# A change to a kernel

A Trainium2 kernel in Tile for eight cores. Each change is traced through the code before it is run; then its result is given, and at the end why.

## The inputs

From the reference program:

~~~python
D_MODEL = 2048
BATCH = 1
SEQ = 256
DEPTH = 1
D_FF = 5632
POOL_WINDOWS = (2, 4, 8, 16)
POOL_GROUPS = 4
POOL_GROUP_DIM = 256
POOL_WIDTH = POOL_GROUPS * POOL_GROUP_DIM
N_HEADS = 16
N_KV_GROUPS = 4
HEADS_PER_GROUP = N_HEADS // N_KV_GROUPS
HEAD_DIM = 128
Q_WIDTH = N_HEADS * HEAD_DIM
KV_WIDTH = N_KV_GROUPS * HEAD_DIM
CMP_BLOCK = 32
CMP_STRIDE = 16
CMP_HIDDEN = 256
SEL_BLOCK = 64
SEL_TOPK = 16
WINDOW = 512
NSA_Q_BLOCK = 64
N_NSA_BRANCHES = 3
FORCE_BONUS = 1000.0
IN_WIDTH = POOL_WIDTH + Q_WIDTH + 6 * KV_WIDTH + N_NSA_BRANCHES * N_HEADS + 2 * D_MODEL
RMS_EPS = 1e-6
kernel_name = 'hybrid_pool_nsa_macaron_block'
_drawn_inputs = setup_float32
def setup_float32(seed: int = 0) -> dict:
    key = jax.random.key(0)
    k = jax.random.split(key, 23)
    L = DEPTH
    f32 = jnp.float32
    def w(kk, shape, fan_in):
        return jax.random.normal(kk, shape, f32) * (fan_in ** -0.5)
    def gain(kk, shape):
        return 1.0 + 0.02 * jax.random.normal(kk, shape, f32)
    return {
        'x': jax.random.normal(k[0], (BATCH, SEQ, D_MODEL), f32),
        'ffn1_norm': gain(k[1], (L, D_MODEL)),
        'ffn1_w_gate': w(k[2], (L, D_MODEL, D_FF), D_MODEL),
        'ffn1_w_up': w(k[3], (L, D_MODEL, D_FF), D_MODEL),
        'ffn1_w_down': w(k[4], (L, D_FF, D_MODEL), D_FF),
        'mix_norm': gain(k[5], (L, D_MODEL)),
        'w_in': w(k[6], (L, D_MODEL, IN_WIDTH), D_MODEL),
        'pool_w': w(k[7], (L, POOL_GROUPS, POOL_GROUP_DIM, POOL_GROUP_DIM), POOL_GROUP_DIM),
        'pool_scale': gain(k[8], (L, POOL_WIDTH)),
        'cmp_pe_k': 0.1 * jax.random.normal(k[9], (L, CMP_BLOCK, HEAD_DIM), f32),
        'cmp_pe_v': 0.1 * jax.random.normal(k[10], (L, CMP_BLOCK, HEAD_DIM), f32),
        'cmp_k_w1': w(k[11], (L, CMP_BLOCK * HEAD_DIM, CMP_HIDDEN), CMP_BLOCK * HEAD_DIM),
        'cmp_k_w2': w(k[12], (L, CMP_HIDDEN, HEAD_DIM), CMP_HIDDEN),
        'cmp_v_w1': w(k[13], (L, CMP_BLOCK * HEAD_DIM, CMP_HIDDEN), CMP_BLOCK * HEAD_DIM),
        'cmp_v_w2': w(k[14], (L, CMP_HIDDEN, HEAD_DIM), CMP_HIDDEN),
        'w_pool_up': w(k[15], (L, POOL_WIDTH, D_MODEL), POOL_WIDTH),
        'w_nsa_up': w(k[16], (L, Q_WIDTH, D_MODEL), Q_WIDTH),
        'w_out': w(k[17], (L, D_MODEL, D_MODEL), D_MODEL),
        'ffn2_norm': gain(k[18], (L, D_MODEL)),
        'ffn2_w_gate': w(k[19], (L, D_MODEL, D_FF), D_MODEL),
        'ffn2_w_up': w(k[20], (L, D_MODEL, D_FF), D_MODEL),
        'ffn2_w_down': w(k[21], (L, D_FF, D_MODEL), D_FF),
        'final_norm': gain(k[22], (D_MODEL,)),
    }
def setup_float32(seed=0):
    import zlib
    import numpy as np
    out = dict(_drawn_inputs(seed))
    spreads = {}
    factors = {'ffn1_norm': 6.281,
     'mix_norm': 5.638,
     'pool_scale': 20.992,
     'cmp_pe_k': 111.962,
     'cmp_pe_v': 109.109,
     'ffn2_norm': 24.939,
     'final_norm': 22.712}
    for name, (base, spread) in spreads.items():
        noise = np.random.default_rng([zlib.crc32(name.encode()), seed]).standard_normal(out[name].shape)
        drawn = base * np.exp(spread * noise) if base else spread * noise
        out[name] = __import__('jax').numpy.asarray(drawn.astype(out[name].dtype))
    for name, factor in factors.items():
        out[name] = (out[name] * factor).astype(out[name].dtype)
    return out
def setup_inputs():
    return {k: jnp.asarray(v).astype(jnp.bfloat16) for k, v in setup_float32(0).items()}
~~~

## The kernel

This version passes the check below. Parts that the changes do not touch are left out, as marked.

~~~python
import ml_dtypes
import numpy as np
from concourse import bass, mybir
from concourse.replica_groups import get_cc_xor_peer_info
BF = mybir.dt.bfloat16
F32 = mybir.dt.float32
ALU = mybir.AluOpType
AF = mybir.ActivationFunctionType
AX = mybir.AxisListType
ET = mybir.EngineType
D = 2048
KT = 16
FF = 704
NEG = -1e30
SCALE = 128 ** -0.5
EPS = 1e-6
WINS = (2, 4, 8, 16)
def input_shard_spec():
    r = ("core_a", "core_b", "hbm")
    return {
        "ffn1_w_gate": (None, None, r),
        "ffn1_w_up": (None, None, r),
# ... lines 23 to 41 left out
    ident = np.eye(128, dtype=np.float32)
# ... lines 43 to 58 left out
def kernel(tc, ins, outs):
    nc = tc.nc
    V, S, P, T = nc.vector, nc.scalar, nc.gpsimd, nc.tensor
# ... lines 62 to 68 left out
    with contextlib.ExitStack() as st:
# ... lines 70 to 72 left out
        pq = st.enter_context(tc.psum_pool(name="pq", bufs=2))
        st.enter_context(tc.manual_schedule())
        def sb(shape, dt, name, tag=None):
            return sp.tile(shape, dt, name=name, tag=tag or name)
        def bank(name, dt=F32):
            return pp.tile([128, 512 if dt == F32 else 1024], dt, name=name, tag="ps")
        def small(name, dt=F32):
            return pq.tile([128, 512 if dt == F32 else 1024], dt, name=name, tag="sm")
        def mm(o, l, r, start, stop):
            return T.matmul(o, l, r, start=start, stop=stop, skip_group_check=True)
        H = (0, 1)
        bufA = [sb([128, 8, 384], BF, f"bufA_{h}") for h in H]
        bufB = [sb([128, 8, 258], BF, f"bufB_{h}") for h in H]
        kvr = [sb([128, 6, 128], BF, f"kvr_{h}") for h in H]
        ppr = [sb([128, 8, 32], F32, f"ppr_{h}") for h in H]
        kcr = [sb([128, 2, 2, 64], BF, f"kcr_{h}") for h in H]
        def view(t, n):
            v = t[:].rearrange("p r f -> p (r f)")[:, :8 * n]
            return v.rearrange("p (r f) -> p r f", r=8)
        rs1 = [view(t, 256) for t in bufA]
        hr1 = [view(t, 258) for t in bufB]
        brc = [view(t, 384) for t in bufA]
        bufC = sb([128, 8, 256], BF, "bufC")
        mrc = [view(bufB[0], 256), view(bufC, 256)]
        hr2 = [view(t, 258) for t in bufA]
        rs2 = [view(t, 256) for t in bufB]
        frc0 = view(bufA[0], 260)
        frc1 = [view(bufA[1], 192), view(bufC, 70)]
        shared = [t[:] for g in (bufA, bufB, kvr, ppr, kcr, [bufC]) for t in g]
        loads = []
        def after(i, j):
            tc.add_manual_dep(
                i.ins, j.ins.name,
                mybir.DependencyInfo(mybir.DependencyClass.Sync, mybir.DependencyReason.DATA),
                reason="load order",
            )
        named = {}
        def load(dst, src, label=None):
            i = nc.sync.dma_start(out=dst, in_=src)
            if label:
                named[label] = i
            size = 1
            for n in dst.shape:
                size *= n
            cost = max(size * 2 / 330e3, 0.36)
            room, j = 5.0 - cost, len(loads)
            while j and loads[j - 1][1] <= room:
                j -= 1
                room -= loads[j][1]
            if j:
                after(i, loads[j - 1][0])
            loads.append((i, cost))
            return i
        const = sb([128, 417], BF, "const")
        xt = sb([128, 2, D], BF, "xt")
        g1r = sb([128, 128], BF, "g1r")
# ... lines 129 to 131 left out
        xv = ins["x"][0].rearrange("(h p) d -> p h d", p=128)
        def load_x(c):
            load(xt[:, :, 512 * c:512 * c + 512], xv[:, :, 512 * c:512 * c + 512])
        def load_gu(wg, wu, nm, tags, between=None):
            tiles = []
            for c in range(4):
                t = wp.tile([128, 4, 2 * FF], BF, name=f"{nm}_{c}", tag=tags[c])
                for a in range(2):
                    if between and (c, a) != (3, 1):
                        between(2 * c + a)
                    r = slice(512 * c + 256 * a, 512 * c + 256 * a + 256)
                    if between and c + a == 0:
                        for k in range(2):
                            load(t[:, k, :FF], wg[0, 128 * k:128 * k + 128, :])
                            load(t[:, k, FF:], wu[0, 128 * k:128 * k + 128, :])
                        continue
                    load(t[:, 2 * a:2 * a + 2, :FF], wg[0, r, :].rearrange("(k p) n -> p k n", p=128), f"{nm}{4 * c + 2 * a}")
                    load(t[:, 2 * a:2 * a + 2, FF:], wu[0, r, :].rearrange("(k p) n -> p k n", p=128), f"{nm}{4 * c + 2 * a + 1}")
                tiles.append(t)
            return tiles
        wdl = wp.tile([128, D], BF, name="wdl", tag="wdl")
        def load_down(wd, nm, tags):
            tiles = []
            for c in range(3):
                t = wp.tile([128, 2 if c < 2 else 1, D], BF, name=f"{nm}_{c}", tag=tags[c])
                for a in range(2):
                    r = 256 * c + 128 * a
                    n = 128 if r < 640 else 64
                    v = t[:, a] if r < 640 else wdl[:]
                    load(v[:n, :1024], wd[0, r:r + n, :1024], f"{nm}{4 * c + 2 * a}")
                    load(v[:n, 1024:], wd[0, r:r + n, 1024:], f"{nm}{4 * c + 2 * a + 1}")
                    tiles.append(v)
            return tiles
        gu1 = load_gu(ins["ffn1_w_gate"], ins["ffn1_w_up"], "gu1", ["ga", "gb", "gc", "gd"], lambda i: load_x({0: 0, 2: 1, 3: 2, 5: 3}[i]) if i in (0, 2, 3, 5) else None)
        xs = sb([128, 2, 256], BF, "xs", tag="kvs_0")
        wd1 = load_down(ins["ffn1_w_down"], "wd1", ["wd_0", "wd_1", "wd_2"])
        gm = sb([128, 2], BF, "gm")
        g2 = sb([128, 2], BF, "g2")
        psc = sb([128, 1], BF, "psc")
        gfin = sb([128, 256], BF, "gfin")
# ... lines 172 to 174 left out
        w1 = wp.tile([128, KT, 512], BF, name="w1", tag="w1")
        wtm = wp.tile([128, KT, 304], BF, name="wtm", tag="wtm")
        w2 = [wp.tile([128, KT, 256], BF, name=f"w2_{i}", tag=("ga", "gb")[i]) for i in range(2)]
        win = ins["w_in"][0]
        def load_in(dst, c0, off, n, kk, label=None):
            src = win[1024 * kk:1024 * kk + 1024, bass.ds(off, n)] if not isinstance(off, int) else \
                win[1024 * kk:1024 * kk + 1024, off:off + n]
            load(dst[:, 8 * kk:8 * kk + 8, c0:c0 + n], src.rearrange("(k p) n -> p k n", p=128), label)
# ... lines 183 to 189 left out
        cw1 = wp.tile([128, 2, 4, 256], BF, name="cw1", tag="cw1")
        cw2 = wp.tile([128, 2, 2, 128], BF, name="cw2", tag="cw2")
        pw = wp.tile([128, 2, 128], BF, name="pw", tag="pw")
        wpu = wp.tile([128, 8, 256], BF, name="wpu", tag="wd_2")
        wnu = wp.tile([128, KT, 256], BF, name="wnu", tag="wd_0")
        wo = wp.tile([128, KT, 256], BF, name="wo", tag="wd_1")
        def load_w2(i):
            for k in H:
                load_in(w2[i], 0, 6192 + 2048 * i + 256 * pid, 256, k, f"w2{i}{k}")
        def load_quarter(t, nm, a):
            load(t[:, 4 * a:4 * a + 4], ins[nm][0, 512 * a:512 * a + 512].rearrange("(k p) n -> p k n", p=128), f"{nm}{a}")
# ... lines 201 to 207 left out
        for i, nm in enumerate(("k", "v")):
            load(cw2[:, i], ins[f"cmp_{nm}_w2"][0].rearrange("(k p) n -> p k n", p=128), f"cw2{i}")
        load(pw[:], ins["pool_w"][0, 0].rearrange("(k p) n -> p k n", p=128))
        load_w2(1)
        for a in range(2):
            load(wpu[:, 4 * a:4 * a + 4], ins["w_pool_up"][0, 512 * a:512 * a + 512].rearrange("(k p) n -> p k n", p=128), f"wpu{a}")
        for a in range(4):
            load_quarter(wnu, "w_nsa_up", a)
        for a in range(4):
            load_quarter(wo, "w_out", a)
        gu2 = load_gu(ins["ffn2_w_gate"], ins["ffn2_w_up"], "gu2", ["w1", "gc", "gd", "ga"])
        ident = const[:, 0:128]
        maskb = const[:, 128:384]
        maska = const[:, 256:384]
        maskc = (const[:, 384:400], const[:, 400:416])
        mean = const[:, 416:417]
        zz = sb([128, 512], BF, "zz", tag="pr")
        V.memset(zz[:], 0.0)
        wps = small("wps")
        for _ in range(6):
            mm(wps[:], zz[:, :128], zz[:], True, True)
        identf = sb([128, 128], F32, "identf")
        V.tensor_copy(out=identf[:], in_=ident)
        onesf = sb([128, 128], F32, "onesf")
        V.memset(onesf[:], 1.0)
        mhalf = sb([128, 1], F32, "mhalf")
        V.memset(mhalf[:], -0.5)
        def tofloat(src, n, name):
            t = sb([128, n], F32, name)
            V.tensor_copy(out=t[:], in_=src)
            return t
# ... lines 239 to 241 left out
        cc = st.enter_context(
            tc.collective(replica_groups=[list(range(8))], shared_outs=shared, sems=24)
        )
        sems = iter(cc.sems)
        unread, sent = [], []
        def done_sem():
            if not unread:
                unread.append(next(sems))
            return unread[0]
        def bcast(dst, src, **kw):
            s = next(sems)
            done = done_sem()
            inc = cc.remote_dma_broadcast_einops(dst.bitcast(F32), src.bitcast(F32), remote_sem=s, local_sem=done, **kw)
            cc.wait_inc(s, inc, acquire=[dst])
            unread.append(src)
        def sources_read():
            done, srcs = unread[0], unread[1:]
            inc = P.remote_dma_broadcast_local_sem_inc * len(srcs) + 16 * (len(sent) // 2)
            srcs += sent
            sent.clear()
            cc.wait_inc(done, inc, acquire_for_writing=srcs, block_collective=True)
            unread.clear()
        mark = sb([128, 128], BF, "mark")
        def release(label):
            after(named[label], P.memset(mark[:], 0.0))
        def allgather(dst, src):
            bcast(dst, src, repeat="R p f -> S p R f")
        def alltoall(dst, src):
            bcast(dst, src, rearrange="R p S f -> S p R f")
        def quad_exchange(h):
# ... lines 272 to 274 left out
            for arm in tc.SwitchCoreId([ET.Pool], n=128):
# ... lines 276 to 296 left out
                cc.remote_dma_fused(out_, local_sem=done)
            cc.wait_inc(s, 16, acquire=[dst[:], kcr[h][:]])
            sent.append(src[:])
            sent.append(kvp[h][:])
        def rms_cols(ssq, name):
            b = sb([128, 1], F32, name + "_b")
            P.tensor_tensor(out=b[:], in0=ssq, in1=mhalf[:], op=ALU.pow)
            return b
        def rms_bcast(rstd, dst, name):
            dg = sb([128, 128], F32, name + "_dg")
            V.tensor_scalar(out=dg[:], in0=identf[:], scalar1=rstd[:, 0:1], scalar2=None, op0=ALU.mult)
            ps = small(name + "_ps")
            T.matmul(ps[:, :128], onesf[:], dg[:], start=True, stop=True)
            V.tensor_copy(out=dst, in_=ps[:, :128])
        def bc(ap, n, w):
            return ap.unsqueeze(1).to_broadcast([128, n, w])
        def joint(tiles, nm):
            t = wp.tile([128, KT, 128], BF, name=nm, tag="joint")
            def part(k0, n, eng):
                eng(
                    out=t[:, k0:k0 + n, :].rearrange("p k (a c) -> p k a c", a=2),
                    in_=tiles[k0 // 4][:, k0 % 4:k0 % 4 + n].rearrange("p k (a c) -> p k a c", a=2)[:, :, :, 640:704],
                )
            return t, part
        def wcol(tiles, k, i):
            kind, j = i
            if kind == "x":
                return j[:, k, :]
            t = tiles[k // 4][:, k % 4, :]
            if kind == "g":
                return t[:, 128 * j:128 * j + 128]
            return t[:, FF + 128 * j:FF + 128 * j + 128]
# ... lines 329 to 335 left out
        V.memset(warm[:], 0.0)
        S.activation(out=warm[:], in_=warm[:], func=AF.Silu)
        g1f = sb([128, KT], F32, "g1f")
        agrp = nc.scalar.partition_id() // 2
        small_loads = [
            (gm[:], ins["mix_norm"][0].rearrange("(k p) -> p k", p=128)),
            (g2[:], ins["ffn2_norm"][0].rearrange("(k p) -> p k", p=128)),
            (psc[:], ins["pool_scale"][0].rearrange("(k p) -> p k", p=128)),
            (gfin[:], ins["final_norm"][:].partition_broadcast(128)),
            (pek[:4, 0, :], ins["cmp_pe_k"][0]),
            (pek[:4, 1, :], ins["cmp_pe_v"][0]),
            (pmat[:], pool_d[bass.ds(agrp, 1)].rearrange("a p f -> p (a f)")),
        ]
        def xchunk(c):
            if c == 0:
                gps = small("g1p")
                T.matmul(gps[:, :KT], g1r[:], ident[:, :KT], start=True, stop=True)
                V.tensor_copy(out=g1f[:], in_=gps[:, :KT])
            ps = small(f"xtp{c}", BF)
            for j in range(4):
                k = 4 * c + j
                for h in H:
                    T.transpose(ps[:, 256 * j + 128 * h:256 * j + 128 * h + 128], xt[:, h, 128 * k:128 * k + 128], ident)
            for j in range(4):
                k = 4 * c + j
                if j % 2 == 0:
                    V.tensor_scalar(out=xT[:, k, :], in0=ps[:, 256 * j:256 * j + 256], scalar1=g1f[:, k:k + 1], scalar2=None, op0=ALU.mult)
                else:
                    S.activation(out=xT[:, k, :], in_=ps[:, 256 * j:256 * j + 256], func=AF.Copy, scale=g1f[:, k:k + 1])
            if c < 3:
                xsquare(c + 1)
        def xsquare(c):
            for h in H:
                S.activation(out=junk[:], in_=xt[:, h, 512 * c:512 * c + 512], func=AF.Square, scale=D ** -0.5, accum_out=ssx[:, h, c:c + 1])
        order1 = [0, 1, 2, 3, 4, 5]
        banks = {i: bank(f"f1_{i}") for i in order1}
        def f1mm(i, k):
            b = banks[i]
            if i < 5:
                mm(b[:, :256], wcol(gu1, k, ("g", i)), xT[:, k, :], k == 0, k == KT - 1)
                mm(b[:, 256:], wcol(gu1, k, ("u", i)), xT[:, k, :], False, k == KT - 1)
            else:
                mm(b[:, :256], wcol(gu1, k, ("x", jt1)), xT[:, k, :], k == 0, k == KT - 1)
        gsi = {}
        def f1scale(i):
# ... lines 381 to 386 left out
            else:
                V.tensor_tensor(out=gs[:64, 0, :], in0=banks[i][:64, :256], in1=rbc1[:64], op=ALU.mult)
                S.activation(out=si[:64], in_=gs[:64, 0, :], func=AF.Silu)
                V.tensor_tensor(out=gs[:64, 1, :], in0=banks[i][64:128, :256], in1=rbc1[64:128], op=ALU.mult)
        def f1prod(i):
            gs, si = gsi[i]
            n = 128 if i < 5 else 64
            V.tensor_tensor(out=hid1[:n, i, :], in0=gs[:n, 1, :], in1=si[:n], op=ALU.mult)
# ... lines 395 to 397 left out
        for c in range(3):
            for a in range(2):
                jpart1(4 * c + 2 * a, 2, P.tensor_copy)
                for k in range(4 * c + 2 * a, 4 * c + 2 * a + 2):
                    for i in order1:
                        f1mm(i, k)
                    if k == (2 if c == 0 else 4 * c + 1):
                        xchunk(c + 1)
                for _ in range(1 + (c + a == 0)):
                    o, i = small_loads.pop(0)
                    nc.scalar.dma_start(out=o, in_=i)
        ssq = sb([128, 2], F32, "ssq")
        V.tensor_reduce(out=ssq[:], in_=ssx[:], axis=AX.X, op=ALU.add)
        rbc1 = sb([128, 256], F32, "rbc1", tag="pps_0")
        rxa = sb([128, 2], F32, "rxa")
        V.tensor_scalar(out=rxa[:], in0=ssq[:], scalar1=EPS, scalar2=None, op0=ALU.add)
        rx = sb([128, 2], F32, "rx")
        P.tensor_tensor(out=rx[:], in0=rxa[:], in1=mhalf[:].to_broadcast([128, 2]), op=ALU.pow)
        for a in range(2):
            jpart1(12 + 2 * a, 2, P.tensor_copy)
        P.tensor_scalar(out=halfi[:], in0=ident, scalar1=0.5, scalar2=None, op0=ALU.mult)
        rxd = sb([128, 256], F32, "rxd", tag="sum_b")
        for h in H:
# ... lines 421 to 434 left out
        V.tensor_copy(out=xs[:], in_=xt[:, :, bass.ds(256 * vpid, 256)])
        gmf = tofloat(gm[:], 2, "gmf")
        g2f = tofloat(g2[:], 2, "g2f")
        pscf = tofloat(psc[:], 1, "pscf")
        yp1 = sb([128, 2, KT, 128], BF, "yp1", tag="xT")
        def d1mm(ps, j, m, k, h, first, last):
            mm(ps[:, 128 * j:128 * j + 128], wd1[k][:, 128 * m:128 * m + 128], hid1[:, k, 128 * h:128 * h + 128], first, last)
        def d1evict(h, b, ps, eng):
            eng(out=yp1[:, h, 4 * b:4 * b + 4, :].rearrange("p a b -> p (a b)"), in_=ps[:])
# ... lines 444 to 475 left out
        def send1(h):
            alltoall(rs1[h], yp1[:, h].rearrange("p (s m) f -> p s (m f)", s=8))
        def sum8(src, name):
            a = sb([128, 4, 256], BF, name + "_a", tag="sum_a")
            V.tensor_tensor(out=a[:], in0=src[:, 0:4, :], in1=src[:, 4:8, :], op=ALU.add)
            b = sb([128, 2, 256], F32, name + "_b", tag="sum_b")
            V.tensor_tensor(out=b[:], in0=a[:, 0:2, :], in1=a[:, 2:4, :], op=ALU.add)
            c = sb([128, 256], F32, name + "_c", tag="sum_c")
            V.tensor_tensor(out=c[:], in0=b[:, 0, :], in1=b[:, 1, :], op=ALU.add)
            return c
        def share_a(hT, gf, name):
            pay = sb([128, 258], BF, name + "_pay")
            sq = sb([128, 2, 128], BF, name + "_sq")
            S.activation(out=sq[:], in_=hT[:], func=AF.Square)
            for m in range(2):
                V.tensor_scalar(out=pay[:, 128 * m:128 * m + 128], in0=hT[:, m, :], scalar1=gf[:, m:m + 1], scalar2=None, op0=ALU.mult)
            return pay, sq
        def share_b(ps_, dst, name):
            pay, sq = ps_
            ps = small(name + "_ss")
            for m in range(2):
                mm(ps[:, 0:1], sq[:, m, :], mean, m == 0, m == 1)
            V.tensor_scalar(out=pay[:, 256:258].bitcast(F32), in0=ps[:, 0:1], scalar1=EPS / 8, scalar2=None, op0=ALU.add)
            allgather(dst, pay[:])
        h1T = [sb([128, 2, 128], F32, f"h1T_{h}") for h in H]
        h2T = [sb([128, 2, 128], F32, f"h2T_{h}") for h in H]
        def resid1(h):
            c = sum8(rs1[h], f"s1_{h}")
            V.scalar_tensor_tensor(out=h1T[h][:], in0=c[:].rearrange("p (a b) -> p a b", a=2), scalar=0.5, in1=xrT[:, :, 128 * h:128 * h + 128], op0=ALU.mult, op1=ALU.add)
            return share_a(h1T[h], gmf, f"sh1_{h}")
        def resid1_pe(h):
            ps = small(f"s1_{h}")
            o = ps[:, :256]
            for r in range(8):
                mm(o, halfi[:], rs1[h][:, r, :], r == 0, False)
            mm(o.rearrange("p (a b) -> p a b", a=2), ident, xrT[:, :, 128 * h:128 * h + 128], False, True)
            v = o.rearrange("p (a b) -> p a b", a=2)
            r = share_a(v, gmf, f"sh1_{h}")
            S.copy(out=h1T[h][:], in_=v)
            return r
        def norm_a(src, name):
            q = sb([128, 1], F32, name + "_q")
            V.tensor_reduce(out=q[:], in_=src.bitcast(F32)[:, :, 128:129].rearrange("p r o -> p o r"), axis=AX.X, op=ALU.add)
            rt = rms_cols(q[:], name)
            dg = sb([128, 128], F32, name + "_dg")
            V.tensor_scalar(out=dg[:], in0=identf[:], scalar1=rt[:, 0:1], scalar2=None, op0=ALU.mult)
            return rt, dg
        def norm_b(ra, name):
            rt, dg = ra
            rb = sb([128, 128], F32, name + "_bc")
            ps = small(name + "_ps")
            T.matmul(ps[:, :128], onesf[:], dg[:], start=True, stop=True)
            S.copy(out=rb[:], in_=ps[:, :128])
            return rt, rb
        def kslice(t, k):
            return t[:, k // 2, 128 * (k % 2):128 * (k % 2) + 128]
# ... lines 532 to 535 left out
        def resid_x():
            psx = small("xrp", BF)
            for m in range(2):
                for h in H:
                    T.transpose(psx[:, 256 * m + 128 * h:256 * m + 128 * h + 128], xs[:, h, 128 * m:128 * m + 128], ident)
            V.tensor_copy(out=xrT[:].rearrange("p a b -> p (a b)"), in_=psx[:, :512])
# ... lines 542 to 545 left out
        S.activation(out=warm[:], in_=warm[:], func=AF.Exp)
# ... lines 547 to 551 left out
        tg = [sb([128, 512], BF, f"tg_{h}") for h in H]
        pj1bank = {}
        def pj1(h, ms=(2, 3, 0, 1)):
            if ms[0] == 2:
                pj1bank[h] = bank(f"pj1_{h}")
            ps = pj1bank[h]
            for m in ms:
                for k in range(KT):
                    mm(ps[:, 128 * m:128 * m + 128], w1[:, k, 128 * m:128 * m + 128], kslice(hr1[h], k), k == 0, k == KT - 1)
            return ps
        def pj1_out(h, ps):
            rt, rb = nrm1[h]
            p3 = ps[:].rearrange("p (a b) -> p a b", a=4)
            V.tensor_tensor(out=kvs[h][:, 0:256].rearrange("p (a b) -> p a b", a=2), in0=p3[:, 2:4], in1=bc(rb[:], 2, 128), op=ALU.mult)
        def pj1_kvp(h, ps):
            rt, rb = nrm1[h]
            p3 = ps[:].rearrange("p (a b) -> p a b", a=4)
            for g in range(2):
                V.tensor_tensor(
                    out=kvp[h][:, :, 32 * g:32 * g + 32].rearrange("p k (c q) -> p k c q", q=4),
                    in0=p3[:, 2 + g].rearrange("p (c k q) -> p k c q", c=8, k=4),
                    in1=rb[:].rearrange("p (c k q) -> p k c q", c=8, k=4), op=ALU.mult)
        def pj1_q(h, ps):
            rt, rb = nrm1[h]
            p3 = ps[:].rearrange("p (a b) -> p a b", a=4)
            V.tensor_tensor(out=qT[h][:], in0=p3[:, 0:2], in1=bc(rb[:], 2, 128), op=ALU.mult)
        pjtbank = {}
        def pjt_mm(h, k0, k1):
            if k0 == 0:
                pjtbank[h] = bank(f"pjt_{h}")
            for k in range(k0, k1):
                mm(pjtbank[h][:, :304], kslice(hr1[h], k), wtm[:, k, :], k == 0, k == KT - 1)
        def pjt_out(h):
            rt, rb = nrm1[h]
            ps2 = pjtbank[h]
            S.activation(out=kvs[h][:, 256:512], in_=ps2[:, 0:256], func=AF.Copy, scale=rt[:, 0:1])
            quad_exchange(h)
        def gates(h):
            rt, rb = nrm1[h]
            ps2 = pjtbank[h]
            rh = sb([128, 1], F32, f"rth_{h}")
            V.tensor_scalar(out=rh[:], in0=rt[:], scalar1=0.5, scalar2=None, op0=ALU.mult)
            gt = sb([128, 48], F32, f"gt_{h}")
            S.activation(out=gt[:], in_=ps2[:, 256:304], func=AF.Tanh, scale=rh[:, 0:1])
            V.tensor_scalar(out=gsel[h][:], in0=gt[:].rearrange("p (b n) -> p b n", b=3)[:, :, bass.ds(2 * vpid, 2)], scalar1=0.5, scalar2=0.5, op0=ALU.mult, op1=ALU.add)
        pj2bank = {}
        def pj2(h, m, k0=0, k1=KT):
            a = m // 2
            if m % 2 == 0 and k0 == 0:
                pj2bank[h, a] = bank(f"pj2_{h}{a}")
            ps = pj2bank[h, a]
            for k in range(k0, k1):
                mm(ps[:, 128 * (m % 2):128 * (m % 2) + 128], w2[a][:, k, 128 * (m % 2):128 * (m % 2) + 128], kslice(hr1[h], k), k == 0, k == KT - 1)
        def pj2_out(h, a):
            rt, rb = nrm1[h]
            gl = sb([128, 2, 128], F32, f"gl_{h}{a}", tag=f"gs1_{a}")
            V.tensor_tensor(out=gl[:], in0=pj2bank[h, a][:, :256].rearrange("p (a b) -> p a b", a=2), in1=bc(rb[:], 2, 128), op=ALU.mult)
            S.activation(out=tg[h][:, 256 * a:256 * a + 256], in_=gl[:].rearrange("p a b -> p (a b)"), func=AF.Tanh, scale=0.5)
        att = [{}, {}]
        HX = sb([128, 4, 16], F32, "HX")
        HB = sb([128, 4, 128], BF, "HB")
        P.memset(HB[:], 0.0)
        pcs = [sb([128, 2, 128], BF, f"pc_{h}") for h in H]
        for h in H:
            P.memset(pcs[h][:], 0.0)
        bpay = [sb([128, 384], BF, f"bpay_{h}") for h in H]
        def cmp1(h):
            cmp1_x(h)
            cmp1_mm(h)
        def cmp1_x(h):
            cx = att[h]["cx"] = sb([128, 2, 32, 4], BF, f"cx_{h}", tag="cx")
            for i in range(2):
                V.tensor_tensor(out=cx[:, i], in0=kcr[h][:, i].rearrange("p a (c q) -> p (a c) q", q=4), in1=bc(peT[:, i, :], 32, 4), op=ALU.add)
        def cmp1_mm(h):
            cx = att[h]["cx"]
            ps = small(f"cp_{h}")
            for i in range(2):
                for m in range(2):
                    o = ps[:, 32 * (2 * i + m):32 * (2 * i + m) + 32]
                    for q in range(4):
                        mm(o, cw1[:, i, q, 128 * m:128 * m + 128], cx[:, i, :, q], q == 0, q == 3)
            pps = sb([128, 4, 2, 32], F32, f"pps_{h}")
            src = ps[:, :128].rearrange("p (b g c) -> p g b c", b=4, g=4)
            V.tensor_copy(out=pps[:, :, 0, :].rearrange("p g (b c) -> p g b c", b=4), in_=src)
            S.copy(out=pps[:, :, 1, :].rearrange("p g (b c) -> p g b c", b=4), in_=src)
            alltoall(ppr[h][:], pps[:].rearrange("p g s f -> p (g s) f"))
        hsum = [sb([128, 2, 32], F32, f"hsum_{h}") for h in H]
        def poolmix(h):
            ps = small(f"pm_{h}")
            for j in range(2):
                o = ps[:, 128 * j:128 * j + 128]
                if h == 0:
                    mm(o, kvr[0][:, 4 + j], pmat[:, 0:128], True, True)
                else:
                    mm(o, kvr[0][:, 4 + j], pmat[:, 128:256], True, False)
                    mm(o, kvr[1][:, 4 + j], pmat[:, 256:384], False, True)
            pl = sb([128, 2, 128], BF, f"pl_{h}")
            S.copy(out=pl[:].rearrange("p a b -> p (a b)"), in_=ps[:, :256])
            return pl
        def poolmix_b(h, pl):
            ps2 = small(f"pa_{h}")
            for j in range(2):
                mm(ps2[:, :128], pw[:, j, :], pl[:, j, :], j == 0, j == 1)
            S.activation(out=bpay[h][:, 256:384], in_=ps2[:, :128], func=AF.Copy, scale=pscf[:, 0:1])
        def cmp2a(h):
            n = 7 if h == 0 else 15
            V.tensor_reduce(out=hsum[h][:], in_=ppr[h][:].rearrange("p (s r) f -> p s f r", s=2), axis=AX.X, op=ALU.add)
            a = [hsum[h][:, s_].rearrange("p (g c) -> p g c", g=4) for s_ in range(2)]
            if h == 0:
                V.tensor_tensor(out=HX[:, :, 0:7], in0=a[0][:, :, 0:7], in1=a[1][:, :, 1:8], op=ALU.add)
                lo = 0
            else:
                pa = hsum[0][:, 0].rearrange("p (g c) -> p g c", g=4)
                V.tensor_tensor(out=HX[:, :, 7:8], in0=pa[:, :, 7:8], in1=a[1][:, :, 0:1], op=ALU.add)
                V.tensor_tensor(out=HX[:, :, 8:15], in0=a[0][:, :, 0:7], in1=a[1][:, :, 1:8], op=ALU.add)
                lo = 7
            th = sb([128, 4, 16], F32, f"th_{h}")
            S.activation(out=th[:, :, lo:n], in_=HX[:, :, lo:n], func=AF.Tanh, scale=0.5)
            att[h]["hb"] = th, lo, n
            att[h]["c2n"] = n
        def cmp2hb(h):
            th, lo, n = att[h]["hb"]
            V.scalar_tensor_tensor(out=HB[:, :, lo:n], in0=th[:, :, lo:n], scalar=1.0, in1=HX[:, :, lo:n], op0=ALU.add, op1=ALU.mult)
# ... lines 675 to 685 left out
        def attn_s(h, b):
            a = att[h]
            if b == 0:
                a["mx"] = sb([128, 4], F32, f"mx_{h}")
                a["sview"] = []
            if h == 0:
                sbk = bank("sc0")
                s4 = sbk[:].rearrange("p (a b) -> p a b", a=4)
                for b in range(2):
                    for e in range(2):
                        mm(s4[:, 2 * b + e], qT[0][:, e, :], kvr[0][:, b], b + e == 0, False)
                mm(s4, ident, bc(maska, 4, 128), False, True)
                a["sview"] = [s4[:, j] for j in range(4)]
                return s4
            sbk = bank(f"sc1{b}")
            s2 = sbk[:].rearrange("p (a b) -> p a b", a=2)
            for e in range(2):
                for kb in range(2):
                    mm(s2[:, e, 128 * kb:128 * kb + 128], qT[1][:, e, :], kvr[kb][:, b], e + kb == 0, False)
            mm(s2, ident, bc(maskb, 2, 256), False, True)
            a["sview"] += [s2[:, 0], s2[:, 1]]
            return s2
        def attn_mx(h, b, sv):
            o = att[h]["mx"][:] if h == 0 else att[h]["mx"][:, 2 * b:2 * b + 2]
            V.tensor_reduce(out=o, in_=sv, axis=AX.X, op=ALU.max)
# ... lines 711 to 731 left out
        def diag(cd):
            cf, dg = cd
            for j in range(4):
                if j < 2:
                    V.tensor_scalar(out=dg[:, j, :], in0=ident, scalar1=cf[:, j:j + 1], scalar2=None, op0=ALU.mult)
                else:
                    S.activation(out=dg[:, j, :], in_=ident, func=AF.Copy, scale=cf[:, j:j + 1])
            return dg
        def attn_e(h, js=None):
            a = att[h]
            w = 128 * (h + 1)
            if not js or js[0] == 0:
                a["pr"] = sb([128, 4, w], BF, f"pr_{h}", tag="pr")
            a["sm"] = exps(h, a["sview"], a["mx"], [a["pr"][:, j, :] for j in range(4)], "s", js, a.get("sm"))
        def attn_e2(h):
            a = att[h]
            a["cd"] = coef(h, a["sm"], gsel[h][:, 1:3].rearrange("p a b -> p (a b)"), "s", 4)
        def attn_c1(h):
            a = att[h]
            a["n"], a["kc"], a["vc"] = cmp2b(h, a["c2n"])
        def attn_c(h):
            a = att[h]
            n, kc = a["n"], a["kc"]
            cb = small(f"scc_{h}")
            c2 = cb[:, :2 * n].rearrange("p (a b) -> p a b", a=2)
            for e in range(2):
                mm(c2[:, e], qT[h][:, e, :], kc[:, 0:n], e == 0, False)
            mm(c2, ident, bc(maskc[h][:, 0:n], 2, n), False, True)
            mx = sb([128, 2], F32, f"mxc_{h}")
            V.tensor_reduce(out=mx[:], in_=c2, axis=AX.X, op=ALU.max)
            a["c2"] = c2, mx
        def attn_ce(h):
            a = att[h]
            n = a["n"]
            c2, mx = a["c2"]
            pc = a["pc"] = pcs[h]
            a["smc"] = exps(h, [c2[:, e] for e in range(2)], mx, [pc[:, e, 0:n] for e in range(2)], "c")
        def attn_c2(h):
            a = att[h]
            a["dgc"] = coef(h, a["smc"], gsel[h][:, 0], "c", 2)
        def attn_p(h):
            a = att[h]
            nk = h + 1
            pr, dg = a["pr"], a["dg"]
            a["pt"] = sb([128, 4 * nk, 128], BF, f"pt_{h}", tag="sum_a")
            a["ptb"] = []
            for b in range(nk):
                ps = bank(f"pt_{h}{b}")
                for j in range(4):
                    mm(ps[:, 128 * j:128 * j + 128], pr[:, j, 128 * b:128 * b + 128], dg[:, j, :], j == 0, True)
                a["ptb"].append(ps)
        def attn_pe(h, b, eng):
            a = att[h]
            eng(out=a["pt"][:, 4 * b:4 * b + 4, :].rearrange("p a b -> p (a b)"), in_=a["ptb"][b][:])
        def attn_pc(h):
            a = att[h]
            n = a["n"]
            ps = small(f"ptc_{h}")
            for e in range(2):
                mm(ps[:, 128 * e:128 * e + 128], a["pc"][:, e, :], a["dgc"][:, e, :], e == 0, True)
            pct = a["pct"] = sb([128, 256], BF, f"pct_{h}")
            S.copy(out=pct[:], in_=ps[:, :256])
        def attn_o(h):
            nk = h + 1
            po = att[h]["po"] = bank(f"po_{h}")
            for e in range(2):
                for b in range(2):
                    for kb in range(nk):
                        mm(po[:, 128 * e:128 * e + 128], kvr[kb][:, 2 + b], att[h]["pt"][:, 4 * kb + 2 * b + e, :], e + b + kb == 0, False)
        def attn_oc(h):
            a = att[h]
            n, po = a["n"], a["po"]
            for e in range(2):
                mm(po[:, 128 * e:128 * e + 128], a["vc"][:], a["pct"][:, 128 * e:128 * e + 128], False, True)
            V.tensor_copy(out=bpay[h][:, 0:256], in_=po[:, :256])
            allgather(brc[h], bpay[h][:])
        upbank = {}
        def up(h):
            up_a(h)
            up_a_out(h)
            up_b(h)
            up_out(h)
        def up_a(h):
            ps = bank(f"upa_{h}")
            for j in range(2):
                for r in range(8):
                    mm(ps[:, 128 * j:128 * j + 128], wpu[:, r, 128 * j:128 * j + 128], brc[h][:, r, 256:384], r == 0, r == 7)
            upbank[h] = [ps]
        def up_a_out(h):
            t = sb([128, 2, 256], F32, f"mg_{h}", tag="sum_b")
            V.scalar_tensor_tensor(out=t[:, 0], in0=tg[h][:, 0:256], scalar=1.0, in1=upbank[h][0][:, :256], op0=ALU.add, op1=ALU.mult)
            upbank[h] = bank(f"up_{h}"), t
        def up_b(h, k0=0, k1=KT):
            ps = upbank[h][0]
            for j in range(2):
                for k in range(k0, k1):
                    mm(ps[:, 128 * j:128 * j + 128], wnu[:, k, 128 * j:128 * j + 128], kslice(brc[h], k), k == 0 and (j == 0 or k1 == KT), k == KT - 1)
        def up_out(h):
            up_out_a(h)
            up_out_b(h)
        def up_out_a(h):
            ps, t = upbank[h]
            V.scalar_tensor_tensor(out=t[:, 1], in0=tg[h][:, 256:512], scalar=1.0, in1=ps[:, :256], op0=ALU.add, op1=ALU.mult)
        def up_out_b(h):
            ps, t = upbank[h]
            mp = sb([128, 256], BF, f"mp_{h}")
            V.tensor_tensor(out=mp[:], in0=t[:, 0], in1=t[:, 1], op=ALU.add)
            allgather(mrc[h], mp[:])
        h2tok = [sb([128, 256], F32, f"h2tok_{h}") for h in H]
        def wout_mm(h, ps, j0, j1):
            if ps is None:
                ps = bank(f"wo_{h}")
            for j, k in [(j, k) for j in range(2) for k in range(KT)][j0:j1]:
                mm(ps[:, 128 * j:128 * j + 128], wo[:, k, 128 * j:128 * j + 128], kslice(mrc[h], k), k == 0, k == KT - 1)
            return ps
        def wout_fin(h, ps):
            V.scalar_tensor_tensor(out=h2T[h][:], in0=ps[:, :256].rearrange("p (a b) -> p a b", a=2), scalar=0.5, in1=h1T[h][:], op0=ALU.mult, op1=ALU.add)
            return share_a(h2T[h], g2f, f"sh2_{h}")
        def wout(h):
            return wout_fin(h, wout_mm(h, None, 0, 32))
        def wout_tok(h):
            pt = small(f"h2t_{h}")
            for j in range(2):
                T.transpose(pt[:, 128 * j:128 * j + 128], h2T[h][:, j, :], identf[:])
            S.copy(out=h2tok[h][:], in_=pt[:, :256])
        hid2 = [hid1[:, :, 128 * h:128 * h + 128] for h in H]
        jt2, jpart2 = joint(gu2, "jt2")
        nrm2 = [None, None]
        def ffn2_part(h, b, ps, k0, k1):
            if b < 2:
                tl = [("g", 2 * b), ("g", 2 * b + 1), ("u", 2 * b), ("u", 2 * b + 1)]
            else:
                tl = [("x", jt2), ("g", 4), ("u", 4)]
            for m, i in enumerate(tl):
                for k in range(k0, k1):
                    first = k == 0 and (m == 0 or k1 == KT)
                    mm(ps[:, 128 * m:128 * m + 128], wcol(gu2, k, i), kslice(hr2[h], k), first, k == KT - 1)
        def ffn2_mm(h, b):
            ps = bank(f"f2_{h}{b}")
            ffn2_part(h, b, ps, 0, KT)
            return ps
# ... lines 873 to 892 left out
        PC = ((0, 192), (192, 64))
# ... lines 894 to 910 left out
            def ev(i):
                b, s0, s1 = blk[i]
                eng = S.copy if i in (0, 2, 4) else V.tensor_copy
                o = pss[i][:, 64 * s0:64 * s1]
                if h == 0:
                    eng(out=y[:, 512 * b + 64 * s0:512 * b + 64 * s1], in_=o)
                else:
                    dst = yv[0][:, :, 64 * b:64 * b + 64] if b < 3 else yv[1][:, s0:s1]
                    eng(out=dst, in_=o.rearrange("p (s f) -> p s f", f=64))
# ... lines 920 to 974 left out
            def store(q, r0, r1):
                q.dma_start(out=rows[:, r0:r1], in_=ob[:, r0:r1])
            def vscale(r0, r1):
                for t, o, n in parts:
                    V.tensor_scalar(out=ob[:, r0:r1, o:o + n], in0=t[:, r0:r1, 0:n], scalar1=rt[:, 0:1], scalar2=None, op0=ALU.mult)
# ... lines 980 to 987 left out
        def nrm1a(h):
            nrm1[h] = norm_a(hr1[h], f"n1_{h}")
        def nrm1b(h):
            nrm1[h] = norm_b(nrm1[h], f"n1_{h}")
        nrm1a(0)
        pay1 = resid1(1)
        p1 = pj1(0)
# ... lines 995 to 1007 left out
        for i in range(2):
            T.matmul(pps_[:, 4 * i:4 * i + 4], pek[:, i, :], ident[:, :4], start=True, stop=True)
        V.tensor_copy(out=peT[:].rearrange("p a b -> p (a b)"), in_=pps_[:, :8])
        nrm1a(1)
        pj2(0, 0)
        pj2(0, 1, 0, 10)
        pj1(1, (2, 3))
        nrm1b(1)
        pj2(0, 1, 10, 16)
        cmp1_x(0)
        sv = attn_s(0, 0)
        cmp1_mm(0)
        release("w_nsa_up0")
        attn_mx(0, 0, sv)
        pl = poolmix(0)
        pj2_out(0, 0)
        attn_e(0)
        p1 = pj1(1, (0, 1))
        cmp2a(0)
        attn_e2(0)
        cmp2hb(0)
        att[0]["dg"] = diag(att[0]["cd"])
        pj1_out(1, p1)
        pjt_mm(1, 0, 12)
        attn_c1(0)
        pjt_mm(1, 12, KT)
        attn_c(0)
        pj1_kvp(1, p1)
        pjt_out(1)
        release("w_out1")
        attn_ce(0)
        attn_p(0)
        attn_pe(0, 0, V.tensor_copy)
        attn_c2(0)
        pj1_q(1, p1)
        poolmix_b(0, pl)
        pj2(0, 2)
        attn_o(0)
        pj2(0, 3, 0, 8)
        attn_pc(0)
        pj2(0, 3, 8, 12)
        attn_oc(0)
        release("w_out3")
        gates(1)
        pj2(0, 3, 12, 16)
        todo = [(m, k) for m in range(4) for k in range(KT)]
        def fill(n):
            for m, k in todo[:n]:
                pj2(1, m, k, k + 1)
            del todo[:n]
        fill(13)
        cmp1_x(1)
        sv0 = attn_s(1, 0)
        attn_mx(1, 0, sv0)
        cmp1_mm(1)
        release("gu21")
        sv1 = attn_s(1, 1)
        attn_mx(1, 1, sv1)
        pl = poolmix(1)
        attn_e(1)
        pj2_out(0, 1)
        fill(10)
        up_a(0)
        up_a_out(0)
        up_b(0, 0, 8)
        cmp2a(1)
        attn_e2(1)
        att[1]["dg"] = diag(att[1]["cd"])
        cmp2hb(1)
        up_b(0, 8, 16)
        up_out_a(0)
        attn_c1(1)
        attn_p(1)
        fill(2)
        attn_c(1)
        attn_pe(1, 1, S.copy)
        attn_ce(1)
        attn_pe(1, 0, V.tensor_copy)
        up_out_b(0)
        release("gu25")
        fill(12)
        attn_o(1)
        poolmix_b(1, pl)
        attn_c2(1)
        fill(8)
        attn_pc(1)
        fill(6)
        attn_oc(1)
        release("gu25")
        fill(9)
        pj2_out(1, 0)
        jpart2(0, 4, V.tensor_copy)
        S.activation(out=warm[:], in_=warm[:], func=AF.Silu)
        w0 = wout(0)
        fill(64)
        share_b(w0, hr2[0], "sh2_0")
        release("gu27")
        wout_tok(0)
        pj2_out(1, 1)
        up(1)
        release("gu29")
        nrm2[0] = norm_a(hr2[0], "n2_0")
        jpart2(4, 4, V.tensor_copy)
        f = [bank(f"f2_0{b}") for b in range(3)]
        for b in range(3):
            ffn2_part(0, b, f[b], 0, 4)
        nrm2[0] = norm_b(nrm2[0], "n2_0")
        ffn2_part(0, 0, f[0], 4, 8)
        w1_ = wout(1)
        ffn2_part(0, 1, f[1], 4, 8)
        ffn2_part(0, 2, f[2], 4, 8)
        share_b(w1_, hr2[1], "sh2_1")
        wout_tok(1)
        jpart2(8, 4, V.tensor_copy)
        for b in range(3):
# ... lines 1123 to 1138 left out
        S.activation(out=warm2[:], in_=warm2[:], func=AF.Sqrt)
# ... lines 1140 to 1145 left out
~~~

## The check

Each version is built for the chip and then run in the instruction-level simulator with its race detector on. The run must end, and the outputs must be finite and agree with the reference within bounds. A version can fail by a data race, a semaphore race, a deadlock, NaN or inf, wrong values, a read of memory that it has not written, or a refusal by the build. The simulator fills memory that was never written with NaN and refuses most reads of bytes that still belong to an earlier tile. Tile gives a tile its slot at its first write; tiles of one tag take their slots in the order in which the code first writes them, while other ready work may be reordered; a deadlock over slots is found when the kernel is built.

## Change 1, to the kernel above

~~~diff
--- before.py
+++ after.py
@@ -81,7 +81,7 @@
         def mm(o, l, r, start, stop):
             return T.matmul(o, l, r, start=start, stop=stop, skip_group_check=True)
         H = (0, 1)
-        bufA = [sb([128, 8, 384], BF, f"bufA_{h}") for h in H]
+        bufA = [sb([128, 8, 260], BF, f"bufA_{h}") for h in H]
         bufB = [sb([128, 8, 258], BF, f"bufB_{h}") for h in H]
         kvr = [sb([128, 6, 128], BF, f"kvr_{h}") for h in H]
         ppr = [sb([128, 8, 32], F32, f"ppr_{h}") for h in H]
@@ -91,14 +91,15 @@
             return v.rearrange("p (r f) -> p r f", r=8)
         rs1 = [view(t, 256) for t in bufA]
         hr1 = [view(t, 258) for t in bufB]
-        brc = [view(t, 384) for t in bufA]
+        brc = [view(t, 256) for t in bufA]
+        plr = [sb([128, 8, 128], BF, f"plr_{h}") for h in H]
         bufC = sb([128, 8, 256], BF, "bufC")
         mrc = [view(bufB[0], 256), view(bufC, 256)]
         hr2 = [view(t, 258) for t in bufA]
         rs2 = [view(t, 256) for t in bufB]
         frc0 = view(bufA[0], 260)
         frc1 = [view(bufA[1], 192), view(bufC, 70)]
-        shared = [t[:] for g in (bufA, bufB, kvr, ppr, kcr, [bufC]) for t in g]
+        shared = [t[:] for g in (bufA, bufB, kvr, ppr, kcr, plr, [bufC]) for t in g]
         loads = []
         def after(i, j):
             tc.add_manual_dep(
@@ -162,7 +163,7 @@
                     load(v[:n, 1024:], wd[0, r:r + n, 1024:], f"{nm}{4 * c + 2 * a + 1}")
                     tiles.append(v)
             return tiles
-        gu1 = load_gu(ins["ffn1_w_gate"], ins["ffn1_w_up"], "gu1", ["ga", "gb", "gc", "gd"], lambda i: load_x({0: 0, 2: 1, 3: 2, 5: 3}[i]) if i in (0, 2, 3, 5) else None)
+        gu1 = load_gu(ins["ffn1_w_gate"], ins["ffn1_w_up"], "gu1", ["ga", "gb", "gc", "gd"], lambda i: load_x({0: 0, 1: 1, 3: 2, 5: 3}[i]) if i in (0, 1, 3, 5) else None)
         xs = sb([128, 2, 256], BF, "xs", tag="kvs_0")
         wd1 = load_down(ins["ffn1_w_down"], "wd1", ["wd_0", "wd_1", "wd_2"])
         gm = sb([128, 2], BF, "gm")
@@ -224,7 +225,7 @@
         zz = sb([128, 512], BF, "zz", tag="pr")
         V.memset(zz[:], 0.0)
         wps = small("wps")
-        for _ in range(6):
+        for _ in range(7):
             mm(wps[:], zz[:, :128], zz[:], True, True)
         identf = sb([128, 128], F32, "identf")
         V.tensor_copy(out=identf[:], in_=ident)
@@ -347,15 +348,18 @@
             (pmat[:], pool_d[bass.ds(agrp, 1)].rearrange("a p f -> p (a f)")),
         ]
         def xchunk(c):
-            if c == 0:
-                gps = small("g1p")
-                T.matmul(gps[:, :KT], g1r[:], ident[:, :KT], start=True, stop=True)
-                V.tensor_copy(out=g1f[:], in_=gps[:, :KT])
             ps = small(f"xtp{c}", BF)
             for j in range(4):
                 k = 4 * c + j
                 for h in H:
                     T.transpose(ps[:, 256 * j + 128 * h:256 * j + 128 * h + 128], xt[:, h, 128 * k:128 * k + 128], ident)
+                if k == 1:
+                    gps = small("g1p")
+                    T.matmul(gps[:, :KT], g1r[:], ident[:, :KT], start=True, stop=True)
+                    V.tensor_copy(out=g1f[:], in_=gps[:, :KT])
+            if c == 0:
+                for _ in range(2):
+                    mm(wps[:, :256], zz[:, :128], zz[:, :256], True, True)
             for j in range(4):
                 k = 4 * c + j
                 if j % 2 == 0:
@@ -401,7 +405,7 @@
                 for k in range(4 * c + 2 * a, 4 * c + 2 * a + 2):
                     for i in order1:
                         f1mm(i, k)
-                    if k == (2 if c == 0 else 4 * c + 1):
+                    if k == 4 * c + 1:
                         xchunk(c + 1)
                 for _ in range(1 + (c + a == 0)):
                     o, i = small_loads.pop(0)
@@ -614,7 +618,8 @@
         pcs = [sb([128, 2, 128], BF, f"pc_{h}") for h in H]
         for h in H:
             P.memset(pcs[h][:], 0.0)
-        bpay = [sb([128, 384], BF, f"bpay_{h}") for h in H]
+        bpay = [sb([128, 256], BF, f"bpay_{h}") for h in H]
+        ppay = [sb([128, 128], BF, f"ppay_{h}") for h in H]
         def cmp1(h):
             cmp1_x(h)
             cmp1_mm(h)
@@ -652,7 +657,8 @@
             ps2 = small(f"pa_{h}")
             for j in range(2):
                 mm(ps2[:, :128], pw[:, j, :], pl[:, j, :], j == 0, j == 1)
-            S.activation(out=bpay[h][:, 256:384], in_=ps2[:, :128], func=AF.Copy, scale=pscf[:, 0:1])
+            S.activation(out=ppay[h][:], in_=ps2[:, :128], func=AF.Copy, scale=pscf[:, 0:1])
+            allgather(plr[h][:], ppay[h][:])
         def cmp2a(h):
             n = 7 if h == 0 else 15
             V.tensor_reduce(out=hsum[h][:], in_=ppr[h][:].rearrange("p (s r) f -> p s f r", s=2), axis=AX.X, op=ALU.add)
@@ -803,7 +809,7 @@
             n, po = a["n"], a["po"]
             for e in range(2):
                 mm(po[:, 128 * e:128 * e + 128], a["vc"][:], a["pct"][:, 128 * e:128 * e + 128], False, True)
-            V.tensor_copy(out=bpay[h][:, 0:256], in_=po[:, :256])
+            V.tensor_copy(out=bpay[h][:], in_=po[:, :256])
             allgather(brc[h], bpay[h][:])
         upbank = {}
         def up(h):
@@ -815,13 +821,16 @@
             ps = bank(f"upa_{h}")
             for j in range(2):
                 for r in range(8):
-                    mm(ps[:, 128 * j:128 * j + 128], wpu[:, r, 128 * j:128 * j + 128], brc[h][:, r, 256:384], r == 0, r == 7)
+                    mm(ps[:, 128 * j:128 * j + 128], wpu[:, r, 128 * j:128 * j + 128], plr[h][:, r, :], r == 0, r == 7)
             upbank[h] = [ps]
+            att[h]["upa"] = ps
         def up_a_out(h):
             t = sb([128, 2, 256], F32, f"mg_{h}", tag="sum_b")
-            V.scalar_tensor_tensor(out=t[:, 0], in0=tg[h][:, 0:256], scalar=1.0, in1=upbank[h][0][:, :256], op0=ALU.add, op1=ALU.mult)
-            upbank[h] = bank(f"up_{h}"), t
+            V.scalar_tensor_tensor(out=t[:, 0], in0=tg[h][:, 0:256], scalar=1.0, in1=att[h]["upa"][:, :256], op0=ALU.add, op1=ALU.mult)
+            att[h]["mg"] = t
         def up_b(h, k0=0, k1=KT):
+            if k0 == 0:
+                upbank[h] = [bank(f"up_{h}")]
             ps = upbank[h][0]
             for j in range(2):
                 for k in range(k0, k1):
@@ -830,12 +839,12 @@
             up_out_a(h)
             up_out_b(h)
         def up_out_a(h):
-            ps, t = upbank[h]
+            ps, t = upbank[h][0], att[h]["mg"]
             V.scalar_tensor_tensor(out=t[:, 1], in0=tg[h][:, 256:512], scalar=1.0, in1=ps[:, :256], op0=ALU.add, op1=ALU.mult)
         def up_out_b(h):
-            ps, t = upbank[h]
+            t = att[h]["mg"]
             mp = sb([128, 256], BF, f"mp_{h}")
-            V.tensor_tensor(out=mp[:], in0=t[:, 0], in1=t[:, 1], op=ALU.add)
+            (V if h else P).tensor_tensor(out=mp[:], in0=t[:, 0], in1=t[:, 1], op=ALU.add)
             allgather(mrc[h], mp[:])
         h2tok = [sb([128, 256], F32, f"h2tok_{h}") for h in H]
         def wout_mm(h, ps, j0, j1):
@@ -1021,8 +1030,11 @@
         attn_mx(0, 0, sv)
         pl = poolmix(0)
         pj2_out(0, 0)
+        pj1(1, (0,))
+        poolmix_b(0, pl)
+        release("w_nsa_up1")
+        p1 = pj1(1, (1,))
         attn_e(0)
-        p1 = pj1(1, (0, 1))
         cmp2a(0)
         attn_e2(0)
         cmp2hb(0)
@@ -1034,48 +1046,50 @@
         attn_c(0)
         pj1_kvp(1, p1)
         pjt_out(1)
-        release("w_out1")
+        release("w_out0")
         attn_ce(0)
         attn_p(0)
         attn_pe(0, 0, V.tensor_copy)
         attn_c2(0)
         pj1_q(1, p1)
-        poolmix_b(0, pl)
         pj2(0, 2)
         attn_o(0)
         pj2(0, 3, 0, 8)
         attn_pc(0)
-        pj2(0, 3, 8, 12)
+        pj2(0, 3, 8, 14)
         attn_oc(0)
         release("w_out3")
         gates(1)
-        pj2(0, 3, 12, 16)
+        pj2(0, 3, 14, 16)
         todo = [(m, k) for m in range(4) for k in range(KT)]
         def fill(n):
             for m, k in todo[:n]:
                 pj2(1, m, k, k + 1)
             del todo[:n]
-        fill(13)
+        up_a(0)
+        fill(3)
         cmp1_x(1)
+        pj2_out(0, 1)
         sv0 = attn_s(1, 0)
         attn_mx(1, 0, sv0)
         cmp1_mm(1)
-        release("gu21")
+        release("gu20")
         sv1 = attn_s(1, 1)
         attn_mx(1, 1, sv1)
         pl = poolmix(1)
+        up_b(0, 0, 6)
+        poolmix_b(1, pl)
+        release("gu21")
         attn_e(1)
-        pj2_out(0, 1)
-        fill(10)
-        up_a(0)
         up_a_out(0)
-        up_b(0, 0, 8)
+        up_b(0, 6, 16)
         cmp2a(1)
+        up_out(0)
+        release("gu22")
         attn_e2(1)
+        cmp2hb(1)
         att[1]["dg"] = diag(att[1]["cd"])
-        cmp2hb(1)
-        up_b(0, 8, 16)
-        up_out_a(0)
+        fill(16)
         attn_c1(1)
         attn_p(1)
         fill(2)
@@ -1083,29 +1097,30 @@
         attn_pe(1, 1, S.copy)
         attn_ce(1)
         attn_pe(1, 0, V.tensor_copy)
-        up_out_b(0)
-        release("gu25")
         fill(12)
         attn_o(1)
-        poolmix_b(1, pl)
         attn_c2(1)
         fill(8)
+        w0ps = wout_mm(0, None, 0, 4)
         attn_pc(1)
-        fill(6)
+        w0ps = wout_mm(0, w0ps, 4, 10)
         attn_oc(1)
-        release("gu25")
-        fill(9)
-        pj2_out(1, 0)
+        release("gu24")
         jpart2(0, 4, V.tensor_copy)
         S.activation(out=warm[:], in_=warm[:], func=AF.Silu)
-        w0 = wout(0)
+        w0 = wout_fin(0, wout_mm(0, w0ps, 10, 32))
+        fill(16)
+        pj2_out(1, 0)
+        share_b(w0, hr2[0], "sh2_0")
+        release("gu25")
+        up_a(1)
+        wout_tok(0)
         fill(64)
-        share_b(w0, hr2[0], "sh2_0")
+        pj2_out(1, 1)
+        up_a_out(1)
+        up_b(1)
+        up_out(1)
         release("gu27")
-        wout_tok(0)
-        pj2_out(1, 1)
-        up(1)
-        release("gu29")
         nrm2[0] = norm_a(hr2[0], "n2_0")
         jpart2(4, 4, V.tensor_copy)
         f = [bank(f"f2_0{b}") for b in range(3)]
~~~

### Trace

1. Hunks, in order.
- `bufA` goes from 384 to 260 columns; `brc` becomes a 256-column view. New `plr_0/1` are [128, 8, 128] BF and join `shared`.
- x chunk 1 loads at slot 1 instead of 2.
- `wps` takes 7 matmuls at the start.
- `xchunk`: `g1p` moves behind the k==1 transposes. Two more `wps` matmuls follow when c==0. This touches tag "sm", 2 slots.
- `xchunk(1)` runs at k==1.
- `bpay` shrinks to 256 and `ppay` is new. `poolmix_b` now gathers `plr`, taking two more semaphores.
- `up_a` reads `plr`. `upa` and `mg` live in `att`, and the `up_` bank is made in `up_b`. `up_out_b(0)` runs on GpSimd.
- The main sequence is reordered, with new release labels, fill counts and a split `wout_mm(0)`.

2. Views of `bufA`. A row holds 8*260 = 2080 elements. `rs1` and `brc` take 2048, `hr2` 2064, `frc0` 2080 and `frc1[0]` 1536. The largest fills the buffer exactly. The SBUF change per partition is -2*8*124*2 = -3968, +2*8*128*2 = +4096, -512 and +512, so +128 bytes. The total cannot be formed.

3. x loads. `between` is called with 0..6, and {0, 1, 3, 5} covers all four chunks. `xchunk(1)` at k==1 fills xT for k 4..7 before `f1mm(i, 4)`. `xsquare(2)` follows it with chunk 2 loaded. Every chunk is written before it is read.

4. The "sm" slots in `xchunk(0)`. `wps` holds slot one and `xtp0` slot two; `g1p` is third. The `wps` matmuls and the k=2,3 transposes are written after the `g1p` matmul. `xtp0` is released only after reads that scale by `g1f`, which needs `g1p`. Is this a cycle? By data, no: `mm(wps[:, :256], zz[:, :128], zz[:, :256], True, True)` needs only `zz`. Once it runs, `wps` is released and `g1p` takes that slot. A cycle exists only if TensorE instructions must be emitted strictly as written. The check says other ready work may be reordered, and both the `wps` matmuls and the transposes are ready. What `manual_schedule` adds to that is not printed, so a deadlock is possible but not shown.

5. `if k == 1` sits inside the loop for every c, but k = 4c+j equals 1 only at c=0, j=1. `g1p` is therefore made once, and `g1f` is written before the first scaling.

6. Semaphores. `sems=24` serves an iterator, and each `bcast` takes one. The printed pairs are rs1, hr1, ppr, quad, brc, mrc and hr2, making 14, or 16 with plr. The rs2 and frc sends, perhaps 5, bring about 21, plus one done semaphore per `sources_read` group. `final`, `quad_exchange` and the `sources_read` calls are left out, so the margin is small and not countable. `sources_read` counts with `len(srcs)`, so the extra sources raise its expected value correctly.

7. `plr` is never another view, so an early remote write overwrites nothing. `ppay[h]` is written whole by the activation before `allgather`. `up_a(0)` reads `plr[0]` behind `acquire=[dst]`. Every peer sends plr[0] from `poolmix_b(0)`, which needs only kvr[0], `pmat` and `pw`, so no cross-core cycle forms.

8. `mrc[0]` overwrites `hr1[0]` in `bufB[0]`. `pj2(0, 3, 14, 16)` reads hr1[0] after this core sends brc[0]; can a peer's mrc[0] come first? The peer's `up_out(0)` stands behind `cmp2a(1)` on VectorE, which needs ppr[1] from every core. This core sends ppr[1] from `cmp1_mm(1)`, after `pj2(0, 3, 14, 16)` on TensorE, where the Trainium skill's TensorE page says matmuls start and complete in program order. `up_out_b(0)` on GpSimd needs `t[:, 1]` from VectorE's `up_out_a`, so the chain survives the engine change.

9. `hr2[0]` overwrites `brc[0]`: a peer sends it after all mrc[0], which follow `up_b(0)`. `hr2[1]` likewise follows `up_b(1)`. Neither now depends on the pool columns, which moved to `plr`.

10. `up_out_b(0)` on GpSimd reads F32 `t` and writes BF `mp`, all in SBUF, which is legal; the Trainium skill's PSUM page bars GpSimd from PSUM only. `mg_1` reuses tag "sum_b" after that read, with no path back from it.

11. `up_b(0, 0, 6)`: j=0, k=0 starts the bank. j=1, k=0 has start False because k1=6, so its clear bits overwrite. `up_b(0, 6, 16)` never visits k=0, so neither half is cleared mid-sum. `up_b(1)` finishes j=0 before j=1 starts. `wout_mm` ranges 0-4, 4-10 and 10-32 keep the j-then-k order. `pj1(1, (0,))` and `(1,)` use the bank made by ms (2, 3).

12. Fills: 3, 16 (19), 2 (21), 12 (33), 8 (41), 16 (57), then the last 7. `pj2_out(1, 0)` needs 32 and stands after 57; `pj2_out(1, 1)` stands after 64. Both read complete sums.

13. "ps" banks; `banks` needs six live. The peak after `up_b(0, 0, 6)` is upa_0, pj2_10, sc10, sc11 and up_0, five. Later pj2_10, pj2_11, po_1 and wo_0 make four, and upa_1 joins after po_1 is freed.

14. Names: `up_a_out` reads `att[h]["upa"]`, set by `up_a`. `up_out_a` reads `upbank[h][0]`, reset by `up_b`, and `mg`, set earlier in both halves. `tg[0]`'s second half comes from `pj2_out(0, 1)`, now before `up_out(0)`.

15. Releases. `w_nsa_up1`, `w_out0`, `w_out3`, `gu20`, `gu21`, `gu22`, `gu24`, `gu25` and `gu27` are all labels that `load_quarter` or `load_gu` makes. Does any work before a release need a later load? `up_b` before `gu22` needs only wnu; `wout_mm` before `gu24` needs wo, both loaded earlier. `jpart2(0, 4)` needs gu20..gu23, gated by releases already past. `jpart2(4, 4)` needs up to gu27, released before it.

16. Weighing: no certain fault stands. The riskiest new accesses are the late `wps` matmuls, closed by their having no operand but `zz`, which lets them run ahead of `g1p`. Should emission be strictly in order, the build would report a slot deadlock. Next comes the semaphore count. The forecast is a pass with those two reservations.

Verdict before the run: it passes the check (chance of passing: 66 in 100).

### Result

The version deadlocked.

~~~text
concourse.bass_interp.DeadlockException: Deadlock detected!
Tile g1p_285 (needed by I-286, InstMatmult from kernel.py::358) is waiting for a slot of tag 'sm' of pool 'pq' (bufs=2); all of that tag's slots are held by wps_240, xtp0_280.
If the tiles on a line above must be live at the same time, raise bufs= for their tag or give some of them another tag.
Core 0, ins I-195, InstDMACopy from kernel.py::112 deadlocked waiting for instruction I-701, InstMemset from kernel.py::267 to complete in instruction I-195
Core 0, ins I-196, InstDMACopy from kernel.py::112 deadlocked waiting for instruction I-195, InstDMACopy from kernel.py::112 to start in instruction I-196
Core 0, ins I-197, InstDMACopy from kernel.py::112 deadlocked waiting for instruction I-790, InstMemset from kernel.py::267 to complete in instruction I-197
Core 0, ins I-197, InstDMACopy from kernel.py::112 deadlocked waiting for instruction I-196, InstDMACopy from kernel.py::112 to start in instruction I-197
Core 0, ins I-200, InstDMACopy from kernel.py::112 deadlocked waiting for instruction I-196, InstDMACopy from kernels/t
~~~

## Trying a fix

The message says that `g1p_285` waits for a slot of tag 'sm' (bufs=2) held by `wps_240` and `xtp0_280`. Step 4 saw this cycle but let it open by reordering. `manual_schedule` is entered, and the TensorE work stands as written: two `k` of transposes, the `g1p` matmul, the later transposes, then the two added `wps` matmuls. `wps` is released only after those, and `xtp0` only after its scaled reads, which need `g1f` from `g1p`. The added `wps` use behind `g1p` set it off. I-701 and I-790 are the `release` memsets for which loads wait, likely stalled in consequence; the last line is cut. The repair must end `wps` before `g1p` is first written. Putting its two matmuls directly before `g1p` keeps them and the later place of `g1p`. No other printed 'sm' tile is reused this late.

~~~diff
--- before.py
+++ after.py
@@ -355,10 +355,9 @@
                     T.transpose(ps[:, 256 * j + 128 * h:256 * j + 128 * h + 128], xt[:, h, 128 * k:128 * k + 128], ident)
                 if k == 1:
+                    for _ in range(2):
+                        mm(wps[:, :256], zz[:, :128], zz[:, :256], True, True)
                     gps = small("g1p")
                     T.matmul(gps[:, :KT], g1r[:], ident[:, :KT], start=True, stop=True)
                     V.tensor_copy(out=g1f[:], in_=gps[:, :KT])
-            if c == 0:
-                for _ in range(2):
-                    mm(wps[:, :256], zz[:, :128], zz[:, :256], True, True)
             for j in range(4):
                 k = 4 * c + j
~~~

After the move every `wps` access precedes `g1p`, so its slot falls free with only `xtp0` live, and `g1p` can produce `g1f` for the scaled reads. Tile counts and space totals do not change. The `k == 1` test still holds once, in chunk 0. What may have been hidden is the rest of the change: the count of 24 semaphores and the cross-core order of the early `plr` and `mrc` sends. Both look sound in the printed code, so a pass is more likely than not. Chance of passing: 85 in 100.

The patched version passed the check.

The run confirms that the order of `wps` and `g1p` was the fault: the patched version passes, simulated only, not run on a chip. The patch cures it and adds no order beyond the written one. It gives up the place of the two `wps` matmuls, which now stand before the k = 2 and k = 3 transposes instead of after them. The pass covers the early `plr` and `mrc` sends only as part of the whole; no run tested those hunks alone. The try's "must" was too strict: making `g1p` ahead of `xtp0`, as before the change, would also break this cycle, since `g1p` could then take the second slot and give it up after its copy while `wps` stays live.

## Why change 1 failed

A tile that waits for a slot can be served only if the last use of some holder neither stands behind the waiting write in an engine's order nor needs its result. Here the last use of `wps` stood behind the `g1p` matmul on TensorE, and the last reads of `xtp0` needed `g1f`. The kernel enters `tc.manual_schedule()`, and TensorE was not reordered there: the late `wps` matmuls needed only `zz` and still did not run ahead of `g1p`, and moving just those two let the version pass. Before the change, `g1p` was made ahead of `xtp0`, and `wps` had no printed use after its first loop, so two slots were enough.

On a chip. The build stops while the instructions are being ordered, so no program exists and nothing reaches a chip.

The trace in hindsight. Step 4 named the three tiles and then let the cycle go: "By data, no", since the late matmuls need only `zz`. It relied on "ready work may be reordered" and did not follow TensorE in written order: four transposes, the `g1p` matmul, four transposes, two `wps` matmuls. It saw `manual_schedule` and left its effect open. Step 16 then called the late `wps` matmuls "closed", though needing no operand but `zz` does not let them pass a matmul written before them.

Step 6's semaphore count was an estimate from left-out sends; the patched version keeps all those lines and passed, so 24 suffice. Step 7's "only" leaves out `pscf`, which scales `ppay`; it comes from a local load, so no cross-core cycle follows. Step 2's unformed space total also proved to fit.

To carry over. When a change adds a late use of a pool's tile or makes a new tile of its tag between two uses, count the live tiles per tag against `bufs` in written order per engine. Under `tc.manual_schedule()`, do not count on a later matmul being lifted over the one that waits for a slot.
